# A change to a kernel

A Trainium2 kernel in Tile for eight cores. Each change is traced through the code before it is run; then its result is given, and at the end why.

## The inputs

From the reference program:

~~~python
D_MODEL = 1024
BATCH = 1
SEQ = 256
DEPTH = 1
HEAD_DIM = D_MODEL // 16
N_FOX_HEADS = 8
N_MOBA_HEADS = 8
FOX_WIDTH = N_FOX_HEADS * HEAD_DIM
MOBA_WIDTH = N_MOBA_HEADS * HEAD_DIM
IN_COLS = 3 * FOX_WIDTH + N_FOX_HEADS + 3 * MOBA_WIDTH + 2 * D_MODEL
Q_BLOCK = 128
MOBA_BLOCK = 256
MOBA_TOPK = 3
MOBA_Q_CHUNK = 32
PEER_HEADS = 8
PEER_N_KEYS = 128
PEER_N_EXPERTS = PEER_N_KEYS * PEER_N_KEYS
PEER_TOPK = 16
PEER_QUERY_DIM = 256
PEER_HALF = PEER_QUERY_DIM // 2
PEER_TOKEN_CHUNK = 128
EPS = 1e-6
NEG = -1e30
kernel_name = "hybrid_fox_moba_peer_adaln_block"
_drawn_inputs = setup_float32
def setup_float32(seed: int = 0) -> dict:
    key = jax.random.key(0)
    ks = jax.random.split(key, 20)
    D = D_MODEL
    nrm = lambda k, shape, s: jax.random.normal(k, shape, jnp.float32) * s
    return {
        "x": nrm(ks[0], (BATCH, SEQ, D), 1.0),
        "c": nrm(ks[1], (BATCH, D), 1.0),
        "w_ada": nrm(ks[2], (DEPTH, D, 6 * D), D ** -0.5),
        "b_ada": nrm(ks[3], (DEPTH, 6 * D), 0.02),
        "norm1_g": 1.0 + nrm(ks[4], (DEPTH, D), 0.05),
        "w_in": nrm(ks[5], (DEPTH, D, IN_COLS), D ** -0.5),
        "b_fgate": jnp.linspace(1.0, 4.0, N_FOX_HEADS, dtype=jnp.float32)[None, :] + nrm(ks[6], (DEPTH, N_FOX_HEADS), 0.1),
        "fox_q_g": 1.0 + nrm(ks[7], (DEPTH, HEAD_DIM), 0.05),
        "fox_k_g": 1.0 + nrm(ks[8], (DEPTH, HEAD_DIM), 0.05),
        "moba_q_g": 1.0 + nrm(ks[9], (DEPTH, HEAD_DIM), 0.05),
        "moba_k_g": 1.0 + nrm(ks[10], (DEPTH, HEAD_DIM), 0.05),
        "w_up_fox": nrm(ks[11], (DEPTH, FOX_WIDTH, D), FOX_WIDTH ** -0.5),
        "w_up_moba": nrm(ks[12], (DEPTH, MOBA_WIDTH, D), MOBA_WIDTH ** -0.5),
        "w_out": nrm(ks[13], (DEPTH, D, D), D ** -0.5),
        "norm2_g": 1.0 + nrm(ks[14], (DEPTH, D), 0.05),
        "w_peer_q": nrm(ks[15], (DEPTH, D, PEER_HEADS * PEER_QUERY_DIM), D ** -0.5),
        "peer_sub_keys": nrm(ks[16], (DEPTH, PEER_HEADS, 2, PEER_N_KEYS, PEER_HALF), PEER_HALF ** -0.5),
        "peer_u": nrm(ks[17], (DEPTH, PEER_N_EXPERTS, D), D ** -0.5),
        "peer_v": nrm(ks[18], (DEPTH, PEER_N_EXPERTS, D), (PEER_HEADS * PEER_TOPK) ** -0.5),
    }
def setup_float32(seed=0):
    import zlib
    import numpy as np
    out = dict(_drawn_inputs(seed))
    spreads = {}
    factors = {'b_ada': 3.555,
     'norm1_g': 3.81,
     'fox_q_g': 8.0,
     'fox_k_g': 8.0,
     'moba_q_g': 8.0,
     'moba_k_g': 8.0,
     'norm2_g': 7.963}
    for name, (base, spread) in spreads.items():
        noise = np.random.default_rng([zlib.crc32(name.encode()), seed]).standard_normal(out[name].shape)
        drawn = base * np.exp(spread * noise) if base else spread * noise
        out[name] = jnp.asarray(drawn.astype(out[name].dtype))
    for name, factor in factors.items():
        out[name] = (out[name] * factor).astype(out[name].dtype)
    return out
def setup_inputs():
    return {k: jnp.asarray(v).astype(jnp.bfloat16) for k, v in setup_float32(0).items()}
~~~

## The kernel

This version passes the check below. Parts that the changes do not touch are left out, as marked.

~~~python
import concourse.bass as bass
from concourse import mybir
F32 = mybir.dt.float32
BF = mybir.dt.bfloat16
U32 = mybir.dt.uint32
AL = mybir.AluOpType
ACT = mybir.ActivationFunctionType
AX = mybir.AxisListType
GROUPS = [list(range(8))]
ALL = ("core_a", "core_b", "hbm")
def input_shard_spec():
    return {
        "c": (None, ALL),
        "w_ada": (None, ALL, None),
        "w_up_fox": (None, None, ALL),
        "w_up_moba": (None, None, ALL),
        "w_out": (None, ALL, None),
        "b_fgate": (None, ALL),
        "w_peer_q": (None, None, ALL),
        "peer_sub_keys": (None, ALL, None, None, None),
        "peer_u": (None, ALL, None),
        "peer_v": (None, ALL, None),
    }
def kernel(tc, ins, outs):
    nc = tc.nc
    P = nc.gpsimd
    def dep(later, earlier, sync=True):
        cls = mybir.DependencyClass.Sync if sync else mybir.DependencyClass.NoSync
        tc.add_manual_dep(later.ins, earlier.ins.name, mybir.DependencyInfo(cls, mybir.DependencyReason.DATA),
                          reason="order")
    class InOrder:
        def __init__(self, engine):
            self.engine, self.last = engine, None
        def __getattr__(self, name):
            f = getattr(self.engine, name)
            if name in ("partition_id", "dma_start"):
                return f
            def call(*a, **k):
                i = f(*a, **k)
                if self.last is not None:
                    dep(i, self.last, sync=False)
                self.last = i
                return i
            return call
    V, S, T = InOrder(nc.vector), InOrder(nc.scalar), InOrder(nc.tensor)
    mm = T.matmul
    def exchange(dst, src, pat, kind, **how):
        with tc.collective(replica_groups=GROUPS, shared_outs=[dst], sems=1) as cc:
            (r,) = cc.sems
            inc = cc.remote_dma_broadcast_einops(dst, src, remote_sem=r, **{kind: pat}, **how)
            cc.wait_inc(r, inc, acquire=[dst])
    def gather(dst, src):
        exchange(dst, src, "R p f -> S p R f", "repeat")
    def alltoall(dst, src):
        exchange(dst, src, "R p S f -> S p R f", "rearrange")
    with tc.sbuf_pool(name="sb", bufs=1) as sb, tc.psum_pool(name="ps", bufs=6) as psp, \
            tc.psum_pool(name="pr", bufs=2) as psr:
        shared = {"wa2": "s2", "wt": "s2", "wa1": "s3", "gs0": "s3", "xr": "s4", "gs1": "s4",
                  "junk": "s5", "h2": "s5", "hh": "s6", "oa0": "s6", "hl": "s7", "oa1": "s7", "wg": "s8", "ob0": "s8",
                  "wi": "s9", "ob1": "s9", "ya": "s10", "y0_s": "s10", "xo_s": "s11", "y0_r": "s11"}
        def tile(name, shape, dt=F32):
            return sb.tile(shape, dt, name=name, tag=shared.get(name, name))
        def bank(name, dt=F32, pool=psp):
            n = 512 if dt == F32 else 1024
            return pool.tile([128, n], dt, name=name, tag="bank")
        last_act = [S.preload_act_table_set("natural_log_exp_and_others")]
        def act(*a, **k):
            i = S.activation(*a, **k)
            dep(i, last_act[0], sync=False)
            return i
        def switch(name, prev):
            i = S.preload_act_table_set(name)
            dep(i, prev, sync=False)
            last_act[0] = i
            return i
        win = ins["w_in"][0]
        last_load = []
        def load(out, in_, after=None):
            i = nc.sync.dma_start(out=out, in_=in_)
            if last_load:
                dep(i, last_load[-1], sync=False)
            last_load.append(i)
            if after is not None:
                dep(i, after)
            return i
        cc_ = tile("cc", [128, 1], BF)
        S.dma_start(out=cc_[:], in_=ins["c"][0].rearrange("(p o) -> p o", o=1))
        vec = tile("vec", [64, 128], BF)
        S.dma_start(out=vec[0:8, :], in_=ins["norm1_g"][0].rearrange("(k p) -> k p", p=128))
        S.dma_start(out=vec[8:16, :], in_=ins["norm2_g"][0].rearrange("(k p) -> k p", p=128))
        S.dma_start(out=vec[16:64, :], in_=ins["b_ada"][0].rearrange("(k p) -> k p", p=128))
        brow = tile("brow", [128, 1], BF)
        V.memset(brow[:], 0.0)
        xr = tile("xr", [128, 2, 1024], BF)
        load(xr[:, 0], ins["x"][0, 0:128])
# ... lines 96 to 98 left out
        pidv = V.partition_id()
        wi = tile("wi", [128, 8, 385], BF)
        def load_wi(j, o, after=None):
            return load(wi[:, :, j * 64:(j + 1) * 64],
                        win[:, bass.ds(pid * 64 + o, 64)].rearrange("(k p) c -> p k c", p=128), after)
        for j, o in enumerate((0, 1544)):
# ... lines 105 to 107 left out
        V.memset(ones_w[:], 1.0)
        def warm(n):
            pw_ = bank("warm", pool=psr)
            for i in range(n):
                mm(pw_[:, 0:256], ones_w[:, 0:128], ones_w[:], start=True, stop=True)
        warm(18)
        ones_b = tile("ones_b", [128, 128], BF)
        ident = tile("ident", [128, 128], BF)
        V.memset(ones_b[:], 1.0)
        P.affine_select(out=ident[:], in_=ones_b[:], pattern=[[1, 128]], base=0, channel_multiplier=-1,
                        compare_op=AL.is_equal, fill=0.0)
        slopes = tile("slopes", [128, 8])
# ... lines 120 to 122 left out
        kpos = tile("kpos", [1, 256])
        P.iota(kpos[:], pattern=[[1, 256]], base=0, channel_multiplier=0, allow_small_or_imprecise_dtypes=True)
        P.memset(alib[:], 0.0)
        eps = tile("eps", [128, 1])
# ... lines 127 to 131 left out
        V.tensor_scalar(alib[0:1, :], kpos[:], slopes[0:1, bass.ds(pidv, 1)], None, AL.mult)
        ones_f = tile("ones_f", [128, 128])
        P.memset(ones_f[:], 1.0)
        identf = tile("identf", [128, 128])
        P.affine_select(out=identf[:], in_=ones_f[:], pattern=[[1, 128]], base=0, channel_multiplier=-1,
                        compare_op=AL.is_equal, fill=0.0)
        tri = tile("tri", [128, 256])
        P.memset(tri[:, 128:256], 1.0)
        P.affine_select(out=tri[:, 0:128], in_=ones_f[:], pattern=[[1, 128]], base=0, channel_multiplier=-1,
                        compare_op=AL.is_ge, fill=0.0)
        ec = tile("ec", [128, 1])
        act(ec[:], cc_[:], ACT.Exp, scale=-1.0)
        V.tensor_scalar_add(ec[:], ec[:], 1.0)
        V.reciprocal(ec[:], ec[:])
        V.tensor_tensor(ec[:], ec[:], cc_[:], AL.mult)
        sc = tile("sc", [128, 2], BF)
        V.tensor_copy(sc[:, 0:1], ec[:])
        V.tensor_tensor(sc[:, 1:2], ec[:], sc[:, 0:1], AL.subtract)
        def modulation(name, w, n, between=None):
            pm = bank(f"pm{name}")
            for j in range(n):
                if between and j == 24:
                    between()
                mm(pm[:, 2 * j:2 * j + 2], w[:, j * 128:(j + 1) * 128], sc[:], start=(j == 0), stop=(j == n - 1))
            mp = tile(f"mp{name}", [128, n])
            i_ = V.tensor_reduce(mp[:], pm[:, 0:2 * n].rearrange("p (j two) -> p j two", two=2), AX.X, AL.add)
            mg = tile(f"mg{name}", [128, 8, n])
            gather(mg[:], mp[:])
            return mg, i_
        def total(name, mg, n):
            m = tile(f"m{name}", [128, n])
            V.tensor_reduce(m[:], mg[:].rearrange("p r j -> p j r"), AX.X, AL.add)
            return m
        junk = tile("junk", [128, 1024], BF)
        rst = tile("rst", [128, 2])
        xn = {}
        dgh = [tile(f"dgh{b}", [128, 128], BF) for b in range(2)]
        dgl = [tile(f"dgl{b}", [128, 128], BF) for b in range(2)]
        def rms(b):
            o = slice(b, b + 1)
            act(junk[:], xr[:, b], ACT.Square, accum_out=rst[:, o])
            act(rst[:, o], rst[:, o], ACT.Ln, scale=1.0 / 1024, bias=eps[:])
            return act(rst[:, o], rst[:, o], ACT.Exp, scale=-0.5)
        def diagonal_high(b):
            V.tensor_scalar(dgh[b][:], ident[:], rst[:, b:b + 1], None, AL.mult)
        def diagonal_low(b):
            V.scalar_tensor_tensor(dgl[b][:], ident[:], rst[:, b:b + 1], dgh[b][:], AL.mult, AL.subtract)
        def diagonal_pool(b):
            dg = tile("dg", [128, 128])
            P.tensor_scalar(dg[:], ident[:], rst[:, b:b + 1], None, AL.mult)
            P.tensor_copy(dgh[b][:], dg[:])
            P.tensor_tensor(dgl[b][:], dg[:], dgh[b][:], AL.subtract)
        def scaled(b, ks, name):
            px = bank(name)
            for i, k in enumerate(ks):
                for n_, dg in ((0, dgh[b]), (1, dgl[b])):
                    mm(px[:, i * 128:(i + 1) * 128], xr[:, b, k * 128:(k + 1) * 128], dg[:], start=(n_ == 0), stop=(n_ == 1))
                xn[b, k] = px[:, i * 128:(i + 1) * 128]
        rms0 = rms(0)
        small_loads = [S.dma_start(out=brow[0:1, :], in_=ins["b_fgate"][:, :])]
        for row, lo, nm in ((0, 0, "fox_q_g"), (0, 64, "moba_q_g"), (1, 0, "fox_k_g"), (1, 64, "moba_k_g")):
            small_loads.append(S.dma_start(out=gvec[row:row + 1, lo:lo + 64], in_=ins[nm][:, :]))
        for i_ in small_loads:
            dep(i_, rms0, sync=False)
        diagonal_high(0)
        ms1, mod_mm = modulation("1", wa1, 16)
        diagonal_low(0)
        scaled(0, (0, 1), "px00")
        scaled(0, (4, 5), "px01")
        negm = tile("negm", [128, 128], BF)
        zer = tile("zer", [128, 128])
        P.memset(zer[:], 0.0)
        P.affine_select(out=negm[:], in_=zer[:], pattern=[[-1, 128]], base=0, channel_multiplier=1,
                        compare_op=AL.is_ge, fill=-1e30)
        iota = tile("iota", [128, 128, 8], BF)
        iok = tile("iok", [128, 16, 16], BF)
        P.iota(iota[:], pattern=[[1, 128], [0, 8]], base=0, channel_multiplier=0, allow_small_or_imprecise_dtypes=True)
        P.iota(iok[:], pattern=[[0, 16], [1, 16]], base=0, channel_multiplier=0, allow_small_or_imprecise_dtypes=True)
        pvt = bank("pvt", BF)
        T.transpose(pvt[:, 0:64], vec[0:64, :], ident[0:64, 0:64])
        vt = tile("vt", [128, 64])
        V.tensor_copy(vt[:], pvt[:, 0:64])
        bvt = vt[:, 16:64]
        scaled(0, (2, 3), "px02")
        scaled(0, (6, 7), "px03")
        warm(6)
        gg = tile("gg", [128, 1])
        def gains():
            pgt = bank("pgt", BF, pool=psr)
            T.transpose(pgt[:, 0:2], gvec[:], ident[0:2, 0:2])
            V.tensor_copy(gt[:], pgt[:, 0:2])
            V.tensor_tensor(gg[:], gt[:, 0:1], gt[:, 1:2], AL.mult)
        gt = tile("gt", [128, 2])
        load_wi(2, 512, after=mod_mm)
        load_wi(3, 2056)
        load(wi[:, :, 384:385], win[:, bass.ds(pid + 1536, 1)].rearrange("(k p) c -> p k c", p=128))
        for j, o in ((4, 1024), (5, 2568)):
            load_wi(j, o)
        load(xr[:, 1], ins["x"][0, 128:256])
        m1 = total("1", ms1, 16)
        a1 = tile("a1", [128, 8])
        sh1 = tile("sh1", [128, 8])
        bhl = tile("bhl", [128, 8, 2], BF)
        V.tensor_tensor(a1[:], m1[:, 8:16], bvt[:, 8:16], AL.add)
        V.scalar_tensor_tensor(a1[:], a1[:], 1.0, vt[:, 0:8], AL.add, AL.mult)
        hh = tile("hh", [128, 2, 8, 128], BF)
        hl = tile("hl", [128, 2, 8, 128], BF)
        def split(b, ks=(0, 4, 2, 6, 1, 5, 3, 7)):
            for k in ks:
                act(hh[:, b, k, :], xn[b, k], ACT.Copy, scale=a1[:, k:k + 1])
                V.scalar_tensor_tensor(hl[:, b, k, :], xn[b, k], a1[:, k:k + 1], hh[:, b, k, :], AL.mult, AL.subtract)
        P.tensor_tensor(sh1[:], m1[:, 0:8], bvt[:, 0:8], AL.add)
        P.tensor_copy(bhl[:, :, 0], sh1[:])
        P.tensor_tensor(bhl[:, :, 1], sh1[:], bhl[:, :, 0], AL.subtract)
        split(0)
        uT = tile("uT", [128, 8, 2048], BF)
        wg = tile("wg", [128, 8, 2, 128], BF)
        for j in range(2):
            load(wg[:, :, j, :], win[:, bass.ds(pid * 128 + 3080 + j * 1024, 128)].rearrange("(k p) c -> p k c", p=128))
        wup = tile("wup", [128, 8, 128], BF)
        load(wup[0:64], ins["w_up_fox"][0].rearrange("(h p) c -> p h c", p=64))
        load(wup[64:128], ins["w_up_moba"][0].rearrange("(h p) c -> p h c", p=64))
        wo = tile("wo", [128, 1024], BF)
        xw = tile("xw", [32, 1024], BF)
        wa2 = tile("wa2", [128, 4096], BF)
        kr = tile("kr", [128, 2, 128], BF)
        wq = tile("wq", [128, 8, 256], BF)
        vv = tile("vv", [128, 16, 1024], BF)
        def load_v(i, after=None, src="peer_v"):
            return load(vv[:, 2 * i:2 * i + 2, :],
                        ins[src][0, i * 256:(i + 1) * 256, :].rearrange("(a p) d -> p a d", p=128), after)
        load(wa2[:], ins["w_ada"][0, :, 2048:6144])
        bcol = tile("bcol", [128, 3])
        fsum = tile("fsum", [128, 1])
        fpr = tile("fpr", [128, 8])
        def qk_bias():
            pbias = bank("pbias", pool=psr)
            for j in range(2):
                for k in range(8):
                    mm(pbias[:, 2 * j:2 * j + 2], wi[:, k, j * 128:(j + 1) * 128], bhl[:, k, :],
                       start=(j == 0 and k == 0), stop=(j == 1 and k == 7))
            V.tensor_reduce(bcol[:, 0:2], pbias[:, 0:4].rearrange("p (j two) -> p j two", two=2), AX.X, AL.add)
        def value_bias():
            pvb = bank("pvb")
            for k in range(8):
                mm(pvb[:, 0:2], wi[:, k, 256:384], bhl[:, k, :], start=(k == 0), stop=(k == 7))
            return lambda: V.tensor_reduce(bcol[:, 2:3], pvb[:, 0:2], AX.X, AL.add)
        def forget_bias():
            V.tensor_tensor(fpr[:], sh1[:], wi[:, :, 384], AL.mult)
            V.tensor_reduce(fsum[:], fpr[:], AX.X, AL.add)
        qkn = tile("qkn", [128, 2, 256])
        qkb = tile("qkb", [128, 2, 256])
        sqk = tile("sqk", [128, 2, 256], BF)
        rqk = tile("rqk", [128, 2, 256])
        vs = tile("vs", [128, 2, 128], BF)
        fz = tile("fz", [128, 2])
        fa = tile("fa", [128, 2])
        lf = tile("lf", [128, 2])
        pz, pv = {}, {}
        def project_qk(b, between=(), order=None):
            between = dict(between)
            pz[b] = bank(f"pz{b}")
            ks = (0, 4, 2, 6, 1, 5, 3, 7)
            order = order or [(k, j) for k in ks for j in range(2)]
            for n, (k, j) in enumerate(order):
                for h_ in (hh, hl):
                    mm(pz[b][:, j * 128:(j + 1) * 128], wi[:, k, j * 128:(j + 1) * 128], h_[:, b, k, :],
                       start=(n == 0 and h_ is hh), stop=(n == 15 and h_ is hl))
                if n in between:
                    between[n]()
        def project_f(b):
            pv[b] = bank(f"pv{b}")
            mm(pv[b][:, 128:129], ones_f[:], fsum[:], start=True, stop=False)
            mm(pv[b][:, 128:129], ones_b[:], brow[:], start=False, stop=False)
            for h_ in (hh, hl):
                for k in range(8):
                    mm(pv[b][:, 128:129], h_[:, b, k, :], wi[:, k, 384:385], start=False, stop=(h_ is hl and k == 7))
        def project_v(b):
            for k in range(8):
                mm(pv[b][:, 0:128], hh[:, b, k, :], wi[:, k, 256:384], start=(k == 0), stop=(k == 7))
        def squares(b):
            for j in range(2):
                act(sqk[:, b, j * 128:(j + 1) * 128], pz[b][:, j * 128:(j + 1) * 128], ACT.Square, bias=bcol[:, j:j + 1])
        def biased(b):
            V.tensor_scalar(qkb[:, b, 0:128], pz[b][:, 0:128], bcol[:, 0:1], gg[:, 0:1], AL.add, AL.mult)
            V.tensor_scalar(qkb[:, b, 128:256], pz[b][:, 128:256], bcol[:, 1:2], None, AL.add)
        def normalise(b):
            pn = bank(f"pn{b}", pool=psr)
            mm(pn[:, 0:256], bones[:], sqk[:, b], start=True, stop=True)
            return pn
        def rsqrt(b, pn, between=None):
            act(rqk[:, b], pn[:, 0:256], ACT.Ln, scale=1.0 / 64, bias=eps[:])
            if between:
                between()
            act(rqk[:, b], rqk[:, b], ACT.Exp, scale=-0.5)
        def scale_qk(b):
            V.tensor_tensor(qkn[:, b], qkb[:, b], rqk[:, b], AL.mult)
        def forget_in(b):
            o = slice(b, b + 1)
            V.tensor_copy(fz[:, o], pv[b][:, 128:129])
            V.scalar_tensor_tensor(fa[:, o], fz[:, o], -1.0, fz[:, o], AL.mult, AL.min)
            V.tensor_scalar(fz[:, o], fz[:, o], 0.0, 8.0, AL.min, AL.mult)
        def forget_exp(b):
            o = slice(b, b + 1)
            act(fa[:, o], fa[:, o], ACT.Exp)
        def forget_ln(b):
            o = slice(b, b + 1)
            act(fa[:, o], fa[:, o], ACT.Ln, bias=1.0)
        def forget_out(b):
            o = slice(b, b + 1)
            V.scalar_tensor_tensor(lf[:, o], fa[:, o], 8.0, fz[:, o], AL.mult, AL.subtract)
        def forget(b):
            forget_in(b)
            forget_exp(b)
            forget_ln(b)
            forget_out(b)
        pb = tile("pb", [128, 2, 384], BF)
        pe = tile("pe", [128, 2, 384])
        pt = tile("pt", [128, 2, 384], BF)
        y_own = tile("y_own", [128, 2, 128], BF)
        ya = tile("ya", [128, 2, 8, 128], BF)
        rz = tile("rz", [128, 2, 2])
        pss = {}
        def scores(q):
            n = (128, 256)[q]
            pss[q] = [bank(f"s{q}{h}", pool=psp if q else psr)[:, 0:n] for h in range(2)]
            def causal(first):
                for h in range(2):
                    mm(pss[q][h][:, n - 128:n], ident[:], negm[:], start=first, stop=False)
            if q == 0:
                causal(True)
            mm(pss[q][1], ones_b[:], alib[:, 0:n], start=(q == 1), stop=False)
            mm(pss[q][0], lf[:, 0:1].to_broadcast([128, 128]), tri[:, 0:n], start=(q == 1), stop=False)
            if q:
                mm(pss[q][0][:, 128:256], lf[:, 1:2].to_broadcast([128, 128]), tri[:, 0:128], start=False, stop=False)
                causal(False)
            for h in range(2):
                r_ = slice(64 * h, 64 * h + 64)
                for kb in range(q + 1):
                    mm(pss[q][h][:, kb * 128:(kb + 1) * 128], qkn[r_, q, 0:128], qkn[r_, kb, 128:256],
                       start=False, stop=(kb == q))
        def softmax(q):
            c0, n = ((0, 128), (128, 256))[q]
            mx = tile(f"mx{q}", [128, 2])
            nm = tile(f"nm{q}", [128, 2])
            zs = tile(f"zs{q}", [128, 2])
            for h in range(2):
                V.tensor_reduce(mx[:, h:h + 1], pss[q][h], AX.X, AL.max)
                V.tensor_scalar(nm[:, h:h + 1], mx[:, h:h + 1], -0.125, None, AL.mult)
                i_ = act(pe[:, h, c0:c0 + n], pss[q][h], ACT.Exp, scale=0.125, bias=nm[:, h:h + 1],
                         accum_out=zs[:, h:h + 1])
            for h in range(2):
                V.reciprocal(rz[:, q, h:h + 1], zs[:, h:h + 1])
                V.tensor_scalar(pb[:, h, c0:c0 + n], pe[:, h, c0:c0 + n], rz[:, q, h:h + 1], None, AL.mult)
            return i_
        def turn(q):
            c0, n = ((0, 128), (128, 256))[q]
            ptp = bank(f"ptp{q}", BF)
            ptv = ptp[:, 0:2 * n].rearrange("p (h c) -> p h c", h=2)
            for h in range(2):
                for c in range(0, n, 128):
                    T.transpose(ptv[:, h, c:c + 128], pb[:, h, c0 + c:c0 + c + 128], ident[:])
            V.tensor_copy(pt[:, :, c0:c0 + n], ptv)
        def values(q):
            c0 = (0, 128)[q]
            py = bank(f"py{q}")
            for h in range(2):
                r_ = slice(64 * h, 64 * h + 64)
                for kb in range(q + 1):
                    mm(py[r_, 0:128], vs[:, kb, r_], pt[:, h, c0 + kb * 128:c0 + (kb + 1) * 128],
                       start=(kb == 0), stop=(kb == q))
            i_ = V.tensor_scalar(y_own[:, q], py[:, 0:128], bcol[:, 2:3], None, AL.add)
            gather(ya[:, q], y_own[:, q])
            return i_
        put = {}
        def turn_u(e):
            put[e] = bank(f"ut{e}", BF)
            for k in range(8):
                T.transpose(put[e][:, k * 128:(k + 1) * 128], vv[:, e, k * 128:(k + 1) * 128], ident[:])
        def keep_u(e, copy):
            return copy(uT[:, :, e * 128:(e + 1) * 128], put[e][:].rearrange("p (k c) -> p k c", k=8))
        def transpose_u(e, copy=None):
            turn_u(e)
            return keep_u(e, copy or S.copy)
        sg = tile("sg", [128, 2, 256])
        gb = tile("gb", [128, 2])
        def gate_bias():
            pgb = bank("pgb")
            for j in range(2):
                for k in range(8):
                    mm(pgb[:, 2 * j:2 * j + 2], wg[:, k, j, :], bhl[:, k, :], start=(j == 0 and k == 0), stop=(j == 1 and k == 7))
            return lambda: V.tensor_reduce(gb[:], pgb[:, 0:4].rearrange("p (j two) -> p j two", two=2), AX.X, AL.add)
        def gates(b):
            pg = bank(f"pg{b}")
            for j in range(2):
                for k in range(8):
                    mm(pg[:, j * 128:(j + 1) * 128], wg[:, k, j, :], hh[:, b, k, :], start=(j == 0 and k == 0),
                       stop=(j == 1 and k == 7))
            return pg
        def gate_sums(b, pg, j):
            V.tensor_scalar(sg[:, b, j * 128:(j + 1) * 128], pg[:, j * 128:(j + 1) * 128], gb[:, j:j + 1], -40.0,
                            AL.add, AL.max)
        def sigmoid_acts(b):
            act(sg[:, b], sg[:, b], ACT.Exp, scale=-1.0)
            act(sg[:, b], sg[:, b], ACT.Ln, bias=1.0)
            return act(sg[:, b], sg[:, b], ACT.Exp, scale=-1.0)
        def sigmoids(b, pg):
            for j in range(2):
                gate_sums(b, pg, j)
            return sigmoid_acts(b)
        mxa = tile("mxa", [128, 2, 256])
        mix = tile("mix", [128, 2, 128], BF)
# ... lines 444 to 455 left out
        def bc(ap):
            return ap.unsqueeze(2).to_broadcast([128, 8, 16])
        def sum_over_cores(name, rec):
            pr_ = bank(name)
            for r in range(8):
                i_ = mm(pr_[:, 0:128], ident[:], rec[:, r, :], start=(r == 0), stop=(r == 7))
            return pr_[:, 0:128], i_
        mix_done = []
        pus = {}
        def mixer_up(b):
            pus[b] = [bank(f"pu{b}{j}") for j in range(2)]
            for j in range(2):
                for h in range(8):
                    i_ = mm(pus[b][j][:, 0:128], wup[64 * j:64 * j + 64, h, :], ya[64 * j:64 * j + 64, b, h, :],
                            start=(h == 0), stop=(h == 7))
            return i_
        def mixer_gate(b):
            for j in range(2):
                V.tensor_tensor(mxa[:, b, j * 128:(j + 1) * 128], sg[:, b, j * 128:(j + 1) * 128], pus[b][j][:, 0:128], AL.mult)
            mix_done.append(V.tensor_tensor(mix[:, b], mxa[:, b, 0:128], mxa[:, b, 128:256], AL.add))
        def mixer_out(b):
            for g in range(2):
                po = bank(f"xo{b}{g}")
                for i in range(4):
                    d = 4 * g + i
                    mm(po[:, i * 128:(i + 1) * 128], wo[:, d * 128:(d + 1) * 128], mix[:, b], start=True, stop=True)
                i_ = (V.tensor_copy if g else S.copy)(xo_s[:, b, :, 4 * g:4 * g + 4, :].rearrange("p s i t -> p i s t"),
                                                      po[:].rearrange("p (i s t) -> p i s t", i=4, s=8))
            alltoall(xo_r[:, b], xo_s[:, b].rearrange("p s i t -> p s (i t)"))
            return i_
        def residual(b):
            red, first = sum_over_cores(f"xor{b}", xo_r[:, b])
            V.tensor_tensor(x2[:, b], red.rearrange("p (k t) -> p k t", k=8), bc(gate1), AL.mult)
            V.tensor_tensor(x2[:, b], x2[:, b], xo[:, b], AL.add)
            act(sq2[:, b], x2[:, b], ACT.Square)
            V.tensor_tensor(xa2[:, b], x2[:, b], bc(a2[:]), AL.mult)
            x2f = x2[:, b].rearrange("p k t -> p (k t)")
            P.tensor_copy(x2p[:, b, 0], x2f)
            P.tensor_tensor(x2p[:, b, 1], x2f, x2p[:, b, 0], AL.subtract)
            return first
        def second_norm(b, between=()):
            between = list(between)
            ps2 = bank(f"ssq2{b}")
            for k in range(8):
                mm(ps2[:, 0:16], ones_b[:], sq2[:, b, k, :], start=(k == 0), stop=(k == 7))
            r_ = rs2[:, b]
            if b == 0:
                act(r_, ps2[:, 0:16], ACT.Ln, scale=1.0 / 1024, bias=eps[:])
                act(r_, r_, ACT.Exp, scale=-0.5)
            else:
                steps = [lambda: V.tensor_scalar(ms2_[:], ps2[:, 0:16], 1.0 / 1024, 1e-6, AL.mult, AL.add),
                         lambda: V.tensor_scalar(nw[:].bitcast(U32), ms2_[:].bitcast(U32), 1, None, AL.logical_shift_right),
                         lambda: V.tensor_scalar(r_.bitcast(U32), nw[:].bitcast(U32), -1.0, float(0x5F3759DF), AL.mult, AL.add)]
                steps += [lambda: V.tensor_tensor(nw[:], r_, r_, AL.mult),
                          lambda: V.scalar_tensor_tensor(nw[:], nw[:], -0.5, ms2_[:], AL.mult, AL.mult),
                          lambda: V.scalar_tensor_tensor(r_, nw[:], 1.5, r_, AL.add, AL.mult)] * 2
                for step in steps:
                    step()
                    if between:
                        between.pop(0)()
            V.tensor_tensor(xa2[:, b], xa2[:, b], r_.unsqueeze(1).to_broadcast([128, 8, 16]), AL.mult)
            if between:
                between.pop(0)()
            done = V.tensor_tensor(h2o[:, b], xa2[:, b], bc(shift2), AL.add)
            gather(h2[:, b], h2o[:, b].rearrange("p k t -> p (k t)"))
            for step in between:
                step()
            return done
        xo = tile("xo", [128, 2, 8, 16])
        kT = tile("kT", [128, 256], BF)
        def own_tokens():
            pw = bank("pw", BF)
            for k in range(8):
                T.transpose(pw[:, k * 32:(k + 1) * 32], xw[:, k * 128:(k + 1) * 128], ident[0:32, 0:32])
            V.tensor_copy(xo[:].rearrange("p b k t -> p k b t"), pw[:, 0:256].rearrange("p (k b t) -> p k b t", k=8, b=2))
        def keys():
            pk_ = bank("pkt", BF)
            for a in range(2):
                T.transpose(pk_[:, a * 128:(a + 1) * 128], kr[:, a, :], ident[:])
            V.tensor_copy(kT[:], pk_[:, 0:256])
# ... lines 536 to 554 left out
        def query(b):
            pq[b] = bank(f"pqq{b}")
            for half in range(2):
                for k in range(8):
                    mm(pq[b][:, half * 128:(half + 1) * 128], wq[:, k, half * 128:(half + 1) * 128], h2v[:, b, k],
                       start=(k == 0), stop=(k == 7))
        def query_keep(b, copy):
            return copy(qT[:, :, b * 128:(b + 1) * 128], pq[b][:, 0:256].rearrange("p (h t) -> p h t", h=2))
        def query_scores(b):
            psc = bank(f"psc{b}", pool=psr)
            for half in range(2):
                mm(psc[:, half * 128:(half + 1) * 128], qT[:, half, b * 128:(b + 1) * 128],
                   kT[:, half * 128:(half + 1) * 128], start=True, stop=True)
            return psc
        def route(b, psc):
            route_top(b, psc)
            route_rest(b)
# ... lines 572 to 589 left out
        def route_top(b, psc):
            for step in top_steps(b, psc):
                step()
        def rest_steps(b):
            cv_ = cand[:, b].rearrange("p a c -> p (a c)")
            wc = tile(f"wc{b}", [128, 256])
            return [
# ... lines 597 to 600 left out
                lambda: V.max(tv[:, b, 8:16], wc[:]),
                lambda: act(gx[:, b], tv[:, b], ACT.Tanh, scale=0.5, bias=nv[:, b:b + 1]),
                lambda: V.max_index(tp[:, b, 0:8], tv[:, b, 0:8], cv_),
                lambda: V.max_index(tp[:, b, 8:16], tv[:, b, 8:16], wc[:]),
# ... lines 605 to 619 left out
        def route_rest(b):
            for step in rest_steps(b):
                step()
        sent = {}
        def send_routes(b):
            ppk = bank(f"ppk{b}", pool=psr)
            for v_ in range(3):
                T.transpose(ppk[0:16, v_ * 128:(v_ + 1) * 128], pkk[:, b, v_, :], identf[:])
            sent[b] = S.copy(pkT[:, b].rearrange("p v t -> p (v t)"), ppk[0:16, 0:384])
            exchange(pr[:, b], pkT[:, b], "R k v (S t) -> S (R k) v t", "rearrange")
        gr = tile("gr", [128, 2, 8, 16, 16], BF)
        oas, obs, gss, dens = {}, {}, {}, {}
        def one_hot(b, v_, g, dst):
            V.tensor_tensor(dst[:, g], pr[:, b, v_, 8 * g:8 * g + 8].unsqueeze(1).to_broadcast([128, 128, 8]), iota[:],
                            AL.is_equal)
        def one_hots(b):
            oa = oas[b] = tile(f"oa{b}", [128, 2, 128, 8], BF)
            ob = obs[b] = tile(f"ob{b}", [128, 2, 128, 8], BF)
            prf = prfs[b] = tile(f"prf{b}", [128, 8])
            V.tensor_copy(prf[:], pr[:, b, 2, 8:16])
            one_hot(b, 1, 1, ob)
            for t in range(8):
                act(ob[:, 1, :, t], ob[:, 1, :, t], ACT.Copy, scale=prf[:, t:t + 1])
            one_hot(b, 1, 0, ob)
            one_hot(b, 0, 0, oa)
            V.tensor_tensor(ob[:, 0], ob[:, 0], pr[:, b, 2, 0:8].unsqueeze(1).to_broadcast([128, 128, 8]), AL.mult)
            one_hot(b, 0, 1, oa)
        prfs = {}
        def densify(b, h, copies):
            if h == 0:
                gss[b] = tile(f"gs{b}", [128, 128, 16], BF)
            oa, ob, gs = oas[b], obs[b], gss[b]
            for j, copy in enumerate(copies):
                g = 2 * h + j
                pgm = bank(f"pgm{b}{g}")
                pgv = pgm[:].rearrange("p (i t) -> p i t", t=4)
                for t in range(4):
                    mm(pgv[:, :, t], ob[:, h, :, 4 * j + t], oa[:, h, :, 4 * j + t], start=True, stop=True)
                dens[b] = copy(gs[:, :, 4 * g:4 * g + 4], pgv)
            if h:
                alltoall(gr[:, b].rearrange("p r i t -> p r (i t)"), gs[:].rearrange("p (s i) t -> p s (i t)", s=8))
# ... lines 661 to 663 left out
        def half_a(b, g, half):
            if half == 0:
                pas[b, g] = bank(f"pa{b}{g}")
            pa = pas[b, g]
            for i in (2 * half, 2 * half + 1):
                e = 4 * g + i
                for k in range(8):
                    i_ = mm(pa[:, i * 128:(i + 1) * 128], uT[:, k, e * 128:(e + 1) * 128], h2v[:, b, k],
                            start=(k == 0), stop=(k == 7))
            return i_
        def gelu(b, g):
            return act(ga[:, b, 4 * g:4 * g + 4].rearrange("p e t -> p (e t)"), pas[b, g][:], ACT.Gelu_apprx_tanh)
        def experts_a(b, g):
            half_a(b, g, 0)
            half_a(b, g, 1)
            return gelu(b, g)
        def weigh(b, es=(0, 4, 8, 12)):
            for e in es:
                V.tensor_tensor(wt[:, b, e:e + 4, :].rearrange("p e (r t) -> p e r t", r=8),
                                ga[:, b, e:e + 4].rearrange("p e (r t) -> p e r t", r=8),
                                gr[:, b, :, e:e + 4, :].rearrange("p r e t -> p e r t"), AL.mult)
        orow, pys = {}, {}
        def experts_y(b, ks, e0, e1):
            n = len(ks)
            if e0 == 0:
                pys[b, ks[0]] = bank(f"yo{b}{ks[0]}")
            py_ = pys[b, ks[0]]
            for e in range(e0, e1):
                for i, d in enumerate(ks):
                    mm(py_[:, i * 128:(i + 1) * 128], vv[:, e, d * 128:(d + 1) * 128], wt[:, b, e, :],
                       start=(e == 0 and i == 0), stop=(e == 15 and i == n - 1))
        def keep_y(b, ks, dst, at, engine):
            n = len(ks)
            v = pys[b, ks[0]][:, 0:n * 128]
            if engine is V:
                return V.tensor_tensor(dst[:, :, at:at + n, :].rearrange("p s i t -> p i s t"),
                                v.rearrange("p (i s t) -> p i s t", i=n, s=8),
                                gate2[:, ks[0]:ks[0] + n].unsqueeze(2).unsqueeze(3).to_broadcast([128, n, 8, 16]), AL.mult)
            else:
                for i, k in enumerate(ks):
                    act(dst[:, :, at + i, :], v[:, i * 128:(i + 1) * 128].rearrange("p (s t) -> p s t", s=8), ACT.Copy,
                        scale=gate2[:, k:k + 1])
        def buffers(name, n):
            return tile(f"{name}_s", [128, 8, n, 16], BF), tile(f"{name}_r", [128, 8, n * 16], BF)
        def send_y(bufs):
            alltoall(bufs[1][:], bufs[0][:].rearrange("p s i t -> p s (i t)"))
        def rows_y(b, k0, n, rec, dst, p0=0):
            m = n * 16
            po = bank(f"yor{b}{k0}")[p0:p0 + m, 0:128]
            for c in range(2):
                mm(po, x2p[:, b, c, k0 * 16:k0 * 16 + m], ident[:], start=(c == 0), stop=False)
            for r in range(8):
                mm(po, rec[:, r, :], ident[:], start=False, stop=(r == 7))
            V.tensor_copy(dst[p0:p0 + m, :], po)
        def emit(name, b, row, k0, n, after=None):
            oall = tile(f"oall{name}", [128, n * 128], BF)
            exchange(oall[:], row, "R (i t) d -> S (R t) (i d)", "repeat", sizes={"t": 16})
            i_ = nc.sync.dma_start(out=outs[0][0, b * 128:(b + 1) * 128, k0 * 128:(k0 + n) * 128], in_=oall[:])
            if after is not None:
                dep(i_, after)
        def values_copy(b):
            (V.tensor_copy if b else S.copy)(vs[:, b], pv[b][:, 0:128])
        order = [(k, 0) for k in (0, 4, 2, 6, 1)] + [(k, 1) for k in (0, 4, 2, 6, 1)]
        order += [(k, j) for k in (5, 3, 7) for j in range(2)]
        project_qk(0, {0: lambda: warm(2), 2: lambda: warm(1), 3: lambda: warm(1), 4: qk_bias}, order)
        forget_bias()
        project_f(0)
        squares(0)
        gains()
        pn0 = normalise(0)
        forget_in(0)
        rsqrt(0, pn0, lambda: forget_exp(0))
        forget_ln(0)
        biased(0)
        warm(3)
        project_v(0)
        keep_value_bias = value_bias()
        warm(2)
        forget_out(0)
        scale_qk(0)
        keep_value_bias()
        rms(1)
        scores(0)
        pg0 = gates(0)
        keep_bias = gate_bias()
        softmax(0)
        keep_bias()
        warm(3)
        values_copy(0)
        diagonal_pool(1)
        gate_sums(0, pg0, 0)
        turn(0)
        gate_sums(0, pg0, 1)
        ya0 = values(0)
        scaled(1, (0, 1, 2, 3), "px10")
        scaled(1, (4, 5, 6, 7), "px11")
        sigmoid_acts(0)
        load(wo[:], ins["w_out"][0], ya0)
        for b in range(2):
            load(xw[b * 16:(b + 1) * 16, :], ins["x"][0, bass.ds(pid * 16 + b * 128, 16)])
        split(1, (0, 4))
        warm(3)
        ms2, mp2 = modulation("2", wa2, 32)
        load_v(0, mp2, "peer_u")
        split(1, (2,))
        mixer_up(0)
        mixer_gate(0)
        warm(4)
        m2 = total("2", ms2, 32)
        V.tensor_tensor(m2[:], m2[:], bvt[:, 16:48], AL.add)
        split(1, (6,))
        xo_done = mixer_out(0)
        load_v(1, xo_done, "peer_u")
        load_v(2, xo_done, "peer_u")
        split(1, (1, 5, 3, 7))
        gate1, shift2, scale2, gate2 = (m2[:, 8 * i:8 * i + 8] for i in range(4))
        a2 = tile("a2", [128, 8])
        V.scalar_tensor_tensor(a2[:], scale2, 1.0, vt[:, 8:16], AL.add, AL.mult)
        own_tokens()
        project_qk(1, {9: lambda: turn_u(0)})
        keep_u(0, S.copy)
        squares(1)
        turn_u(1)
        keep_u(1, V.tensor_copy)
        residual(0)
        project_f(1)
        pn1 = normalise(1)
        biased(1)
        forget_in(1)
        h2a = second_norm(0)
        load_v(3, h2a, "peer_u")
        load(wq[:], ins["w_peer_q"][0].rearrange("(k p) c -> p k c", p=128))
        load(kr[:], ins["peer_sub_keys"][0, 0].rearrange("a n c -> n a c"))
        turn_u(2)
        rsqrt(1, pn1, lambda: forget_exp(1))
        forget_ln(1)
        forget_out(1)
        scale_qk(1)
        keep_u(2, V.tensor_copy)
        turn_u(3)
        keep_u(3, S.copy)
        project_v(1)
        values_copy(1)
        scores(1)
        softmax(1)
        pg1 = gates(1)
        turn_u(4)
        keep_u(4, S.copy)
        half_a(0, 0, 0)
        turn(1)
        gate_sums(1, pg1, 0)
        gate_sums(1, pg1, 1)
        half_a(0, 0, 1)
        ya1 = values(1)
        load_v(4, ya1, "peer_u")
        load_v(5, None, "peer_u")
        switch("gelu_apprx_tanh_and_others", sigmoid_acts(1))
        turn_u(5)
        keep_u(5, V.tensor_copy)
        keys()
        query(0)
        query_keep(0, V.tensor_copy)
        turn_u(6)
        keep_u(6, S.copy)
        gelu(0, 0)
        mixer_up(1)
        mixer_gate(1)
        psc0 = query_scores(0)
        top = top_steps(0, psc0)
        half_a(0, 1, 0)
        for _ in range(3):
            top.pop(0)()
        xo1 = mixer_out(1)
        load_v(6, xo1, "peer_u")
        load_v(7, None, "peer_u")
        turn_u(7)
        keep_u(7, S.copy)
        turn_u(8)
        keep_u(8, S.copy)
        half_a(0, 1, 1)
        gelu(0, 1)
        for step in top:
            step()
        rest = rest_steps(0)
        for _ in range(5):
            rest.pop(0)()
        turn_u(9)
        keep_u(9, S.copy)
        xor1 = residual(1)
        load_v(0, xor1)
        load_v(1)
        turn_u(10)
        keep_u(10, S.copy)
        half_a(0, 2, 0)
        turn_u(11)
        for _ in range(3):
            rest.pop(0)()
        keep_u(11, V.tensor_copy)
        h2b = second_norm(1, rest[:3])
        turn_u(12)
        keep_u(12, S.copy)
        half_a(0, 2, 1)
        gelu(0, 2)
        turn_u(13)
        keep_u(13, S.copy)
        turn_u(14)
        half_a(0, 3, 0)
        keep_u(14, S.copy)
        load_v(2, h2b)
        load_v(3)
        for step in rest[3:]:
            step()
        turn_u(15)
        keep_u(15, S.copy)
        query(1)
        query_keep(1, S.copy)
        send_routes(0)
        psc1 = query_scores(1)
        load_v(4, half_a(1, 0, 0))
        load_v(5)
        load_v(6)
        load_v(7)
        route_top(1, psc1)
        half_a(0, 3, 1)
        gelu(0, 3)
        half_a(1, 0, 1)
        gelu(1, 0)
        one_hots(0)
        half_a(1, 1, 0)
        half_a(1, 1, 1)
        densify(0, 0, (S.copy, S.copy))
        half_a(1, 2, 0)
        rest = rest_steps(1)
        for _ in range(6):
            rest.pop(0)()
        densify(0, 1, (S.copy, S.copy))
        gelu(1, 1)
        half_a(1, 2, 1)
        gelu(1, 2)
        for step in rest:
            step()
        weigh(0)
        half_a(1, 3, 0)
        half_a(1, 3, 1)
        send_routes(1)
        gelu(1, 3)
        lo, hi = (0, 1, 2, 3), (4, 5, 6, 7)
        y0, y1, y2, y3 = buffers("y0", 8), buffers("y1", 4), buffers("y2", 2), buffers("y3", 2)
        orow0 = tile("orow0", [128, 128], BF)
        orow1 = tile("orow1", [64, 128], BF)
        orow2 = tile("orow2", [64, 128], BF)
        one_hots(1)
        experts_y(0, lo, 0, 14)
        densify(1, 0, (S.copy, S.copy))
        experts_y(0, lo, 14, 16)
        densify(1, 1, (S.copy, V.tensor_copy))
        keep_y(0, lo, y0[0], 0, S)
        experts_y(0, hi, 0, 16)
        weigh(1)
        keep_y(0, hi, y0[0], 4, S)
        send_y(y0)
        experts_y(1, lo, 0, 11)
        rows_y(0, 0, 8, y0[1], orow0)
        experts_y(1, lo, 11, 16)
        y1_done = keep_y(1, lo, y1[0], 0, V)
        emit("0", 0, orow0[:], 0, 8, after=y1_done)
        send_y(y1)
        experts_y(1, (4, 5), 0, 14)
        rows_y(1, 0, 4, y1[1], orow1)
        experts_y(1, (4, 5), 14, 16)
        keep_y(1, (4, 5), y2[0], 0, V)
        send_y(y2)
        emit("1", 1, orow1[:], 0, 4)
        experts_y(1, (6, 7), 0, 14)
        rows_y(1, 4, 2, y2[1], orow2)
        experts_y(1, (6, 7), 14, 16)
        keep_y(1, (6, 7), y3[0], 0, V)
        send_y(y3)
        rows_y(1, 6, 2, y3[1], orow2, 32)
        emit("2", 1, orow2[:], 4, 4)
~~~

## The check

Each version is built for the chip and then run in the instruction-level simulator with its race detector on. The run must end, and the outputs must be finite and agree with the reference within bounds. A version can fail by a data race, a semaphore race, a deadlock, NaN or inf, wrong values, a read of memory that it has not written, or a refusal by the build. The simulator fills memory that was never written with NaN and refuses most reads of bytes that still belong to an earlier tile. Tile gives a tile its slot at its first write; tiles of one tag take their slots in the order in which the code first writes them, while other ready work may be reordered; a deadlock over slots is found when the kernel is built.

## Change 1, to the kernel above

~~~diff
--- before.py
+++ after.py
@@ -238,8 +238,12 @@
         hl = tile("hl", [128, 2, 8, 128], BF)
         def split(b, ks=(0, 4, 2, 6, 1, 5, 3, 7)):
             for k in ks:
-                act(hh[:, b, k, :], xn[b, k], ACT.Copy, scale=a1[:, k:k + 1])
-                V.scalar_tensor_tensor(hl[:, b, k, :], xn[b, k], a1[:, k:k + 1], hh[:, b, k, :], AL.mult, AL.subtract)
+                split_high(b, k)
+                split_low(b, k)
+        def split_high(b, k):
+            act(hh[:, b, k, :], xn[b, k], ACT.Copy, scale=a1[:, k:k + 1])
+        def split_low(b, k):
+            V.scalar_tensor_tensor(hl[:, b, k, :], xn[b, k], a1[:, k:k + 1], hh[:, b, k, :], AL.mult, AL.subtract)
         P.tensor_tensor(sh1[:], m1[:, 0:8], bvt[:, 0:8], AL.add)
         P.tensor_copy(bhl[:, :, 0], sh1[:])
         P.tensor_tensor(bhl[:, :, 1], sh1[:], bhl[:, :, 0], AL.subtract)
@@ -299,6 +303,23 @@
                        start=(n == 0 and h_ is hh), stop=(n == 15 and h_ is hl))
                 if n in between:
                     between[n]()
+        def qk_part(b, ks, first=False, last=False):
+            if first:
+                pz[b] = bank(f"pz{b}")
+            for k in ks:
+                for h_ in (hh, hl):
+                    for j in range(2):
+                        mm(pz[b][:, j * 128:(j + 1) * 128], wi[:, k, j * 128:(j + 1) * 128], h_[:, b, k, :],
+                           start=(first and k == ks[0] and h_ is hh and j == 0),
+                           stop=(last and k == ks[-1] and h_ is hl and j == 1))
+        def project_fv(b):
+            pv[b] = bank(f"pv{b}")
+            for k in range(8):
+                mm(pv[b][:, 0:129], hh[:, b, k, :], wi[:, k, 256:385], start=(k == 0), stop=False)
+            for k in range(8):
+                mm(pv[b][:, 128:129], hl[:, b, k, :], wi[:, k, 384:385], start=False, stop=False)
+            mm(pv[b][:, 128:129], ones_f[:], fsum[:], start=False, stop=False)
+            mm(pv[b][:, 128:129], ones_b[:], brow[:], start=False, stop=True)
         def project_f(b):
             pv[b] = bank(f"pv{b}")
             mm(pv[b][:, 128:129], ones_f[:], fsum[:], start=True, stop=False)
@@ -748,65 +769,69 @@
         keep_bias = gate_bias()
         softmax(0)
         keep_bias()
-        warm(3)
-        values_copy(0)
         diagonal_pool(1)
         gate_sums(0, pg0, 0)
+        scaled(1, (0, 1, 2, 3), "px10")
         turn(0)
+        scaled(1, (4, 5, 6, 7), "px11")
         gate_sums(0, pg0, 1)
+        for k in range(4):
+            split_high(1, k)
         ya0 = values(0)
-        scaled(1, (0, 1, 2, 3), "px10")
-        scaled(1, (4, 5, 6, 7), "px11")
-        sigmoid_acts(0)
         load(wo[:], ins["w_out"][0], ya0)
         for b in range(2):
             load(xw[b * 16:(b + 1) * 16, :], ins["x"][0, bass.ds(pid * 16 + b * 128, 16)])
-        split(1, (0, 4))
-        warm(3)
+        split_high(1, 4)
+        split_high(1, 5)
+        for k in range(6):
+            split_low(1, k)
+        sigmoid_acts(0)
+        split_high(1, 6)
+        split_high(1, 7)
+        qk_part(1, (0, 1, 2, 3), first=True)
         ms2, mp2 = modulation("2", wa2, 32)
         load_v(0, mp2, "peer_u")
-        split(1, (2,))
+        qk_part(1, (4, 5))
+        split_low(1, 6)
+        split_low(1, 7)
         mixer_up(0)
+        qk_part(1, (6, 7), last=True)
         mixer_gate(0)
-        warm(4)
         m2 = total("2", ms2, 32)
         V.tensor_tensor(m2[:], m2[:], bvt[:, 16:48], AL.add)
-        split(1, (6,))
+        gate1, shift2, scale2, gate2 = (m2[:, 8 * i:8 * i + 8] for i in range(4))
         xo_done = mixer_out(0)
         load_v(1, xo_done, "peer_u")
         load_v(2, xo_done, "peer_u")
-        split(1, (1, 5, 3, 7))
-        gate1, shift2, scale2, gate2 = (m2[:, 8 * i:8 * i + 8] for i in range(4))
+        squares(1)
         a2 = tile("a2", [128, 8])
         V.scalar_tensor_tensor(a2[:], scale2, 1.0, vt[:, 8:16], AL.add, AL.mult)
         own_tokens()
-        project_qk(1, {9: lambda: turn_u(0)})
-        keep_u(0, S.copy)
-        squares(1)
-        turn_u(1)
-        keep_u(1, V.tensor_copy)
-        residual(0)
-        project_f(1)
+        project_fv(1)
         pn1 = normalise(1)
         biased(1)
         forget_in(1)
+        rsqrt(1, pn1, lambda: forget_exp(1))
+        forget_ln(1)
+        forget_out(1)
+        scale_qk(1)
+        pg1 = gates(1)
+        turn_u(0)
+        keep_u(0, S.copy)
+        residual(0)
+        turn_u(1)
         h2a = second_norm(0)
         load_v(3, h2a, "peer_u")
         load(wq[:], ins["w_peer_q"][0].rearrange("(k p) c -> p k c", p=128))
         load(kr[:], ins["peer_sub_keys"][0, 0].rearrange("a n c -> n a c"))
-        turn_u(2)
-        rsqrt(1, pn1, lambda: forget_exp(1))
-        forget_ln(1)
-        forget_out(1)
-        scale_qk(1)
-        keep_u(2, V.tensor_copy)
-        turn_u(3)
-        keep_u(3, S.copy)
-        project_v(1)
+        keep_u(1, S.copy)
         values_copy(1)
         scores(1)
+        turn_u(2)
+        turn_u(3)
         softmax(1)
-        pg1 = gates(1)
+        keep_u(2, S.copy)
+        keep_u(3, V.tensor_copy)
         turn_u(4)
         keep_u(4, S.copy)
         half_a(0, 0, 0)
@@ -913,12 +938,12 @@
         orow1 = tile("orow1", [64, 128], BF)
         orow2 = tile("orow2", [64, 128], BF)
         one_hots(1)
-        experts_y(0, lo, 0, 14)
+        experts_y(0, lo, 0, 16)
         densify(1, 0, (S.copy, S.copy))
-        experts_y(0, lo, 14, 16)
+        experts_y(0, hi, 0, 2)
         densify(1, 1, (S.copy, V.tensor_copy))
         keep_y(0, lo, y0[0], 0, S)
-        experts_y(0, hi, 0, 16)
+        experts_y(0, hi, 2, 16)
         weigh(1)
         keep_y(0, hi, y0[0], 4, S)
         send_y(y0)
~~~

### Trace

1. The hunks, in order.
 - Hunk 1 splits `split` into `split_high` (ScalarE, writes `hh[:, b, k]`) and `split_low` (VectorE, writes `hl[:, b, k]`). Both read PSUM `xn[b, k]` and `a1`.
 - Hunk 2 adds `qk_part` (writes bank `pz{b}`) and `project_fv` (writes bank `pv{b}`, columns 0 to 128).
 - Hunk 3 reorders the middle of the program. `px10` and `px11` are made around `turn(0)`; the new projections serve b=1; `gates(1)` and several `turn_u`/`keep_u` calls move; some `warm` calls and `values_copy(0)` are removed.
 - Hunk 4 moves the border of `experts_y` for b=0: `lo` runs 0 to 16 at once, and `hi` runs 0 to 2, then 2 to 16.
 - No semaphore, pool tag or tile shape is edited.

2. Hunk 1: are the names defined before they are called? `split(0)` is called after the three `P.` lines, and both new functions are defined before it. The operands are the ones the old body had. For `split(0)`, ScalarE and VectorE alternate per k as before. This is a plain rewrite.

3. Hunk 2, `qk_part`: do the accumulation flags cover each column once? The calls are `(0,1,2,3)` with `first=True`, then `(4,5)`, then `(6,7)` with `last=True`. The first matmul is k=0, `hh`, j=0, with `start` true. It clears the bits of the whole bank on all four quadrants, since the output has 128 partitions. The next, k=0, `hh`, j=1, has `start` false and meets clear bits in columns 128 to 255, so it overwrites. That is the rule the Trainium skill's page on PSUM states. The middle trip, k=4, adds. The last, k=7, `hl`, j=1, has `stop` true. Each of the eight k contributes `hh` and `hl` for both j, as `project_qk` did.

4. `project_fv`: trip k=0 writes `pv[b][:, 0:129]` with `start`; `wi[:, k, 256:385]` is 129 columns, and 384 is the last index of the 385. Trips 1 to 7 add. The `hl` matmuls, the `fsum` row and the `brow` row then touch column 128 only, which already has its bit set, so they add. Columns 0 to 127 get the value projection with `hh` alone, as in `project_v`. The last matmul that touches them has `stop=False`, but `last_mm` behaves like 0x0 in the same page. The sums are complete.

5. Are `hh` and `hl` of b=1 written before use? `split_high(1, 0..3)` comes before `values(0)`; 4 and 5 and `split_low(1, 0..5)` come before `qk_part(1, (0,1,2,3), ...)`. `split_high(1, 6)` and `(1, 7)` also come before it, and `split_low(1, 6)`, `(1, 7)` come before `qk_part(1, (6, 7), last=True)`. `xn[1, k]` comes from `scaled(1, (0,1,2,3), "px10")` and `scaled(1, (4,5,6,7), "px11")`, after `diagonal_pool(1)`. All are present.

6. PSUM slots of the six-buffer pool: can the new order run out? After `turn(0)` and `values(0)`, the banks still needed are `px10`, `px11`, then `pz1` and `pm2`; `pu00` and `pu01` make six. `px10` and `px11` end at `split_low(1, 7)`, in VectorE order before `mixer_gate(0)`, and that instruction waits on nothing of the mixer. `xo00` therefore finds a slot. Later `pg1` stays live until `gate_sums(1, pg1, 1)`. Around `scores(1)` the live set is `pg1`, `s10`, `s11`, `ut2`, `ut3`, with `ut1` ended by `keep_u(1, S.copy)` and `pv1` by `values_copy(1)`, both issued before `scores(1)`. The printed order holds within six.

7. The removed blocks. `warm` calls write only their own `psr` bank and feed nothing. The other removal is
 `-        values_copy(0)`.
 Its body is `(V.tensor_copy if b else S.copy)(vs[:, b], pv[b][:, 0:128])`. For b=0 it is what writes `vs[:, 0]`. Is it added again elsewhere? The added lines of hunk 3 hold `split_high`, `split_low`, `qk_part`, `project_fv(1)`, and moved calls. `values_copy(1)` stands as a context line, and no `values_copy(0)` appears. Hunk 4 has none, and the text between the hunks is unchanged.

8. Who reads `vs[:, 0]`? `values(0)` runs
 `mm(py[r_, 0:128], vs[:, kb, r_], pt[:, h, ...], start=(kb == 0), stop=(kb == q))`
 with q=0, so kb=0 only: h=0 reads `vs[:, 0, 0:64]` and h=1 reads `vs[:, 0, 64:128]`. `values(1)` reads kb=0 and kb=1 as well.

9. Could another instruction write that half? `vs = tile("vs", [128, 2, 128], BF)` has its own tag, since `shared` has no entry for it. There is no memset of `vs`, and `project_v(0)` writes only PSUM `pv[0]`. The only writer left is `values_copy(1)`, which fills `vs[:, 1]`, and it stands far after `values(0)` in the code. At the read in `values(0)` the tile has had no write at all, so no slot has been given to it by one. Even with an address, the bytes of `vs[:, 0]` hold only what never-written memory holds. The suspicion does not close.

10. Does the value projection of b=0 reach `y_own` another way? `y_own[:, 0]` is `py` plus `bcol[:, 2:3]`, so everything but the bias comes through `vs[:, 0]`. The result is gathered into `ya[:, 0]` and used by `mixer_up(0)`; nothing masks it.

11. The remaining places, briefly. `gate1, shift2, scale2, gate2` are named after `m2` and before `a2` and `residual(0)`. `squares(1)` reads `pz[1]` after its last part, with `bcol` from b=0. `normalise(1)`, `rsqrt` and `scale_qk` keep their producer order. In hunk 4, `experts_y(0, hi, 0, 2)` opens bank `yo04` beside `yo00` and the four `pgm` banks, six in all, and `pgm` copies on ScalarE precede `keep_y`. Both column groups still run e=0 to 15. No further fault appears; the left-out parts of `rest_steps` and `top_steps` do not bear on this.

12. Weighing. The one fault is the lost `values_copy(0)`. It is certain on every schedule, since no instruction writes `vs[:, 0]`, and it is met at the first matmul of `values(0)`. Its nature is a read of memory never written; NaN in `y_own` would be only its consequence if the read were let through. The forecast is a failure as an unwritten read, with NaN the second possibility.

Verdict before the run: it reads memory that it has not written, or goes out of bounds (chance of passing: 2 in 100).

### Result

The version read memory that it had not written, or went out of bounds.

~~~text
concourse.bass_interp.WorkerFailure: Worker process crashed during simulation: 1 (exit code 1), 2 (exit code 1), 3 (exit code 1), 4 (exit code 1), 5 (exit code 1), 6 (exit code 1), 7 (exit code 1), 8 (exit code 1)
Worker 1 raised RuntimeError: Attempt to read data for sbuf tensor vs_323 (id: 63) accessed memory that's uninitialized
(The other workers' errors are in this exception's `raised`, and on stderr.)
~~~

## Trying a fix

Steps 7 to 9 found it: the message's `vs_323` is the tile `vs`, whose half `vs[:, 0]` `values(0)` reads without a writer; worker 1 names it. The repair restores `values_copy(0)` after `keep_bias()`, its old place on ScalarE, before `px10` needs a slot.

~~~diff
--- before.py
+++ after.py
@@ -770,4 +770,5 @@
         softmax(0)
         keep_bias()
+        values_copy(0)
         diagonal_pool(1)
         gate_sums(0, pg0, 0)
~~~

`values_copy(0)` fills `vs[:, 0]` from `pv[0]`, complete since `project_v(0)`, and Tile makes `values(0)` wait for it. The copy also ends `pv0` before the new banks are asked for. The risk is a second fault hidden behind this stop: the new projections' values. Recounting gives at most six live banks, so passing is likely. Chance of passing: 90 in 100.

The patched version passed the check.

The run confirms that the missing write was the only thing the check refused; the patched version was not run on a chip. The patch cures the fault: `vs[:, 0]` gets the real value projection, and nothing of the change is given up except that one deletion. By the code, the copy could stand elsewhere between `project_v(0)` and `values(0)`. The new projections and the moved `experts_y` border passed only together, not each alone.

## Why change 1 failed

The check's own statement decides the case: memory must be written before a matmul reads it. Before the change, `values_copy(0)` after `softmax(0)` and `keep_bias()` met it, ahead of `values(0)` in the code.

A chip would be harmed too (not run): by the code, the attention output of the first 128 tokens would be formed from whatever bytes SBUF held there, and that of the last 128 tokens in part, since `values(1)` reads `vs[:, 0]` as well.

The trace in hindsight. Step 7 decided it by asking whether the removed `values_copy(0)` returned anywhere; steps 8 and 9 found the reader and ruled out another writer. The result settles which symptom comes first: the simulator refused the read, so NaN in `y_own` was not reached. The patched version adds only this one line and passes, so the new projections, the slot order of step 6 and the changed `experts_y` border get through the build and the simulator. Step 6 is inexact where it has `px10` end at `split_low(1, 7)`: `px10` holds k=0 to 3, so its last reader is `split_low(1, 3)`, and only `px11` lasts until `split_low(1, 7)`. Its bound of six is not harmed by this. Step 11 mentions the left-out lines, but nothing decisive rested on them.

To carry over. When a reordering removes a call from a sequence, look for the same call with the same argument among the added or kept lines, and if it is gone, find who else writes the part of the tile it filled before that part's first reader.
